# A change to a kernel

A Trainium2 kernel in raw Bass. Each change is traced through the code before it is run; then its result is given, and at the end why.

## The inputs

From the reference program:

~~~python
D_MODEL = 1024
BATCH = 1
SEQ = 256
DEPTH = 1
CONV_WIDTH = D_MODEL
CONV_K = 3
RWKV_HEAD = 64
RWKV_HEADS = D_MODEL // RWKV_HEAD
RWKV_WIDTH = RWKV_HEADS * RWKV_HEAD
DECAY_LORA = 64
AAA_LORA = 64
GATE_LORA = 160
N_EXPERTS = 32
TOP_K = 4
D_FF = D_MODEL
SWIGLU_ALPHA = 1.702
SWIGLU_LIMIT = 7.0
MOE_BLOCK = 256
NORM_EPS = 1e-5
GN_EPS = 64e-5
CONV_COLS = 3 * CONV_WIDTH
RWKV_COLS = 3 * RWKV_WIDTH + DECAY_LORA + AAA_LORA + GATE_LORA
GATE_COLS = 2 * D_MODEL
PROJ_COLS = CONV_COLS + RWKV_COLS + GATE_COLS
kernel_name = "hybrid_conv_rwkv7_moe_block"
_drawn_inputs = setup_inputs
def setup_inputs(seed: int = 0) -> dict:
    key = jax.random.key(seed)
    ks = jax.random.split(key, 24)
    L = DEPTH
    nrm = lambda k, shape, scale: jax.random.normal(k, shape, jnp.float32) * scale
    return {
        "x": nrm(ks[0], (BATCH, SEQ, D_MODEL), 1.0),
        "norm_mix_g": 1.0 + nrm(ks[1], (L, D_MODEL), 0.02),
        "w_in": nrm(ks[2], (L, D_MODEL, PROJ_COLS), D_MODEL ** -0.5),
        "conv_w": nrm(ks[3], (L, CONV_K, CONV_WIDTH), CONV_K ** -0.5),
        "shift_mu": jax.random.uniform(ks[4], (L, RWKV_COLS), jnp.float32),
        "decay_w0": jax.random.uniform(ks[5], (L, RWKV_WIDTH), jnp.float32, minval=-6.0, maxval=-1.0),
        "decay_w2": nrm(ks[6], (L, DECAY_LORA, RWKV_WIDTH), 0.1 * DECAY_LORA ** -0.5),
        "iclr_a0": nrm(ks[7], (L, RWKV_WIDTH), 0.5),
        "iclr_a2": nrm(ks[8], (L, AAA_LORA, RWKV_WIDTH), 0.1 * AAA_LORA ** -0.5),
        "gate_g2": nrm(ks[9], (L, GATE_LORA, RWKV_WIDTH), GATE_LORA ** -0.5),
        "k_k": 0.85 + nrm(ks[10], (L, RWKV_WIDTH), 0.02),
        "k_a": 1.0 + nrm(ks[11], (L, RWKV_WIDTH), 0.02),
        "r_k": nrm(ks[12], (L, RWKV_HEADS, RWKV_HEAD), 0.1),
        "ln_x_g": 1.0 + nrm(ks[13], (L, RWKV_WIDTH), 0.02),
        "ln_x_b": nrm(ks[14], (L, RWKV_WIDTH), 0.01),
        "w_out": nrm(ks[15], (L, D_MODEL, D_MODEL), D_MODEL ** -0.5),
        "norm_ffn_g": 1.0 + nrm(ks[16], (L, D_MODEL), 0.02),
        "router_w": nrm(ks[17], (L, D_MODEL, N_EXPERTS), D_MODEL ** -0.5),
        "router_b": nrm(ks[18], (L, N_EXPERTS), 0.01),
        "exp_w1": nrm(ks[19], (L, N_EXPERTS, D_MODEL, 2 * D_FF), D_MODEL ** -0.5),
        "exp_b1": nrm(ks[20], (L, N_EXPERTS, 2 * D_FF), 0.01),
        "exp_w2": nrm(ks[21], (L, N_EXPERTS, D_FF, D_MODEL), D_FF ** -0.5),
        "exp_b2": nrm(ks[22], (L, N_EXPERTS, D_MODEL), 0.01),
        "norm_final_g": 1.0 + nrm(ks[23], (D_MODEL,), 0.02),
    }
def setup_inputs(seed=0):
    import zlib
    import numpy as np
    out = dict(_drawn_inputs(seed))
    spreads = {}
    factors = {'decay_w2': 8.0,
     'k_k': 3.589,
     'k_a': 4.402,
     'ln_x_g': 3.316,
     'ln_x_b': 5.148,
     'exp_b1': 8.0,
     'exp_b2': 8.0,
     'norm_final_g': 2.9}
    for name, (base, spread) in spreads.items():
        noise = np.random.default_rng([zlib.crc32(name.encode()), seed]).standard_normal(out[name].shape)
        drawn = base * np.exp(spread * noise) if base else spread * noise
        out[name] = __import__('jax').numpy.asarray(drawn.astype(out[name].dtype))
    for name, factor in factors.items():
        out[name] = (out[name] * factor).astype(out[name].dtype)
    return out
~~~

## The kernel

This version passes the check below. Parts that the changes do not touch are left out, as marked.

~~~python
from contextlib import ExitStack
import numpy as np
import concourse.bass as bass
from concourse import mybir
ALU = mybir.AluOpType
ACT = mybir.ActivationFunctionType
F32 = mybir.dt.float32
BF16 = mybir.dt.bfloat16
I32 = mybir.dt.int32
U32 = mybir.dt.uint32
AX_X = mybir.AxisListType.X
P = 128
T = 256
D = 1024
TT = T // P
KT = D // P
HEAD = 64
E = 32
TOP = 4
CAP = 64
NORM_EPS, GN_EPS = 1e-5, 64e-5
ALPHA, LIMIT = 1.702, 7.0
KAPPA = float(np.exp(-0.5))
FAR = 1.0e4
COL_GB, COL_GC, COL_XIN = 0, D, 2 * D
COL_R, COL_K, COL_V = 3 * D, 4 * D, 5 * D
COL_LORA = 6 * D
LORA = 288
COL_GATE_CONV = COL_LORA + LORA
COL_GATE_RWKV = COL_GATE_CONV + D
CHUNK = 512
NCH = T // HEAD
CONSTS = [("ident", P), ("above", P), ("head_ones", P), ("ones", P), ("slot", P), ("expert", E), ("pick", E),
# ... lines 34 to 39 left out
NCONST = _n
PARAMS = [("norm_mix_g", 8), ("mu_r", 8), ("mu_k", 8), ("mu_v", 8), ("mu_lora", 3), ("w0", 8), ("a0", 8),
# ... lines 42 to 46 left out
NPAR = _n
# ... lines 48 to 63 left out
def build(nc, x, w_in, w_out, norm_ffn_g, norm_final_g, w2, a2, g2, router_w, router_b,
          exp_w1, exp_b1, exp_w2, exp_b2, params, consts, out):
    with ExitStack() as ctx:
        def sb(name, shape, dt=F32):
            return ctx.enter_context(nc.sbuf_tensor(name, shape, dt))
        def sem(name):
            return ctx.enter_context(nc.semaphore(name))
        ring = sb("ring", [P, 16, 2048])
# ... lines 72 to 76 left out
        XN, CS, SW, XI, TMP, BON, G = (arr(flat(i)) for i in (i_XN, i_CS, i_SW, i_XI, i_TMP, i_BON, i_G))
        Y = SW
        N_KEPT = NCONST - 144 - 2 * P
# ... lines 80 to 82 left out
        col = sb("col", [P, 64])
        spare = ring[:, 15]
        late = sb("late", [P, 400])
        hots = sb("hots", [P, TT * TOP * E])
# ... lines 87 to 94 left out
        dec = sb("dec", [P, KT, NCH - 1])
        gn = sb("gn", [P, 2, 4, KT])
        C = lambda n, w=P: cst[:, C_AT[n]:C_AT[n] + w]
        pc = lambda n, m, h=P: par[0:h, P_AT[n] + m:P_AT[n] + m + 1]
        ps = [ctx.enter_context(nc.psum_tensor(f"ps{i}", [P, 512], F32)) for i in range(8)]
        UNIT = KT * HEAD
        unit = lambda t, i: t[:, i * UNIT:(i + 1) * UNIT]
        mE, mAK, mRK, mRB = ([unit(t, c) for c in range(NCH)] for t in (ring[:, 11], flat(i_CS), flat(i_TMP), flat(i_GC)))
        temps = (flat(i_GB), spare, ring[:, 4], ring[:, 5])
        mAT, mA, mA2, mL = ([unit(t, i) for t in temps] for i in range(4))
        mS, mP, mPT = mAT, mA, mA2
        yt = [unit(flat(i_GB), i) for i in range(2)]
        sq = left1[:, 0:UNIT]
        gffn, gfin = flat(i_GB)[:, 1024:2048], flat(i_CS)[:, 0:1024]
        HG = (flat(i_CS)[:, 1024:2048], flat(i_GB)[:, 0:1024])
        const_in = sem("const_in")
        x_in = [sem(f"x_in{t}") for t in range(TT)]
        b1_in = sem("b1_in")
        factors_ready = sem("factors_ready")
        y_squared = sem("y_squared")
        y_var = sem("y_var")
        y_root = sem("y_root")
        y_normed = sem("y_normed")
        y_turned = sem("y_turned")
        lora_in = sem("lora_in")
        slot_in = [sem(f"slot_in{i}") for i in range(12)]
        xres_in = sem("xres_in")
        late_in = sem("late_in")
        h3_cast = sem("h3_cast")
        h3_left = sem("h3_left")
        group_in = [sem(f"group_in{i}") for i in range(4)]
        w2_half_in = [sem(f"w2_half_in{i}") for i in range(4)]
        gfin_in = sem("gfin_in")
        half_in = {(1, 1): sem("refill_half_in"), (3, 1): sem("last_half_in")}
        last_sum = sem("last_sum")
        scaled_on_pool = sem("scaled_on_pool")
        merged = sem("merged")
        y_gated = sem("y_gated")
        hs_copied = sem("hs_copied")
        const_rest = sem("const_rest")
        key_made = sem("key_made")
        factor_made = sem("factor_made")
        norm_max = sem("norm_max")
        norm_root = sem("norm_root")
        norm_inv = sem("norm_inv")
        norm_spread = sem("norm_spread")
        x_mixed = sem("x_mixed")
        conv_done = sem("conv_done")
        gb_mixed = sem("gb_mixed")
        scr_used = sem("scr_used")
        conv_added = sem("conv_added")
        bonus_made = sem("bonus_made")
        dve_chain = sem("dve_chain")
        act_chain = sem("act_chain")
        act_rms = sem("act_rms")
        dve_rms = sem("dve_rms")
        xt_ready = sem("xt_ready")
        xn_ready = sem("xn_ready")
        blk_done = sem("blk_done")
        blk_scaled = sem("blk_scaled")
        blk_shifted = sem("blk_shifted")
        blk_copied = sem("blk_copied")
        lora_act = sem("lora_act")
        lora_done = sem("lora_done")
        mu_in = sem("mu_in")
        lora_copied = sem("lora_copied")
        dve_step = sem("dve_step")
# ... lines 162 to 206 left out
        w_used = sem("w_used")
# ... lines 208 to 225 left out
        NIN = len(stream)
        LOADS = [0, 1, 2, 0, 1, 2, 0] + [1, 0] * 5 + [2, 1]
        def chunk(n):
            s = 2 * LOADS[n]
            return ring[:, s:s + 2, :].rearrange("p s c -> p (s c)").rearrange("p (k c) -> p k c", k=KT)
        def chunk_in(n):
            parts = [len(stream[i]) if i < NIN else 1 for i in range(n + 1) if LOADS[i] == LOADS[n]]
            return slot_in[2 * LOADS[n]], 16 * sum(parts)
        def buffer_before(n):
            return max(i for i in range(n) if LOADS[i] == LOADS[n])
        blocks = [(0, 0, P), (0, P, P), (0, 2 * P, 32)]
# ... lines 237 to 246 left out
        N_SHIFT, N_FIRST = 27, 19
        u_mix, scr = flat(i_G2)[:, 1536:1792], flat(i_G2)[:, 1792:2048]
        def bank_of(b):
            return ps[b % 4 if b < N_FIRST else b % 2]
        def block_of(kind, m):
            return kinds.index((kind, m))
        def copies(kind, m):
            return {"gate_rwkv": m, "gc": KT + 4 * (m // 2) + m % 2, "gate_conv": KT + 4 * (m // 2) + 2 + m % 2}[kind] + 1
        def blocks_until(n):
            return max(i for i, blk in enumerate(blocks) if blk[0] == n) + 1
        BANK_A, BANK_B = (2, 4, 6, 2), (3, 5, 7, 3)
        Z, U, S_, Y_, TURN_Y = 4, 5, 6, 7, (2, 3, 2, 3)
        MERGE_AT = ((0, 1, 1), (0, 0, 0), (0, 1, 1), (0, 1, 0))
        def flat_ring(i):
            return ring[:, i]
        def shifted(b):
            if b < 3:
                return XI[:, 1 + b, :]
            return (Kt, R, V)[(b - 3) // 8][:, (b - 3) % 8, :]
        GROUP = [8, 12, 4, 0]
        def group(u, j):
            return (3 * u + j) % 4
        def slot(u, k):
            return GROUP[group(u, k // 4)] + k % 4
        def visits(u, j):
            return sum(group(a, b) == group(u, j) for a in range(u + 1) for b in range(3) if (a, b) <= (u, j))
        HB = flat(i_XN).rearrange("p (t d) -> p t d", t=TT)
        HN = flat(i_CS).rearrange("p (t d) -> p t d", t=TT)
        HNT = arr(flat(i_XI))
# ... lines 276 to 310 left out
        def _(sp):
# ... lines 312 to 314 left out
            sp.dma_start(par[:], params).then_inc(const_in, 16)
            for n in range(NIN + 2):
                if n == NIN:
                    sp.wait_ge(dve_e[2], 11)
                    sp.wait_ge(dve_e[3], 11)
                elif n >= 3:
                    sp.wait_ge(blk_done, blocks_until(buffer_before(n)))
                s, _ = chunk_in(n)
                if n < NIN:
                    at = 0
                    for c0, width in stream[n]:
                        sp.dma_start(chunk(n)[:, :, at:at + width],
                                     w_in[0].rearrange("(k p) n -> p k n", p=P)[:, :, c0:c0 + width]).then_inc(s, 16)
                        at += width
                else:
                    c0 = (n - NIN) * CHUNK
                    sp.dma_start(chunk(n)[:, :, :],
                                 w_out[0].rearrange("(k p) n -> p k n", p=P)[:, :, c0:c0 + CHUNK]).then_inc(s, 16)
                if n == 1:
                    sp.dma_start(flat(i_GB)[0:64, 0:D], w2[0]).then_inc(lora_in, 16)
                    sp.dma_start(flat(i_GB)[64:128, 0:D], a2[0]).then_inc(lora_in, 16)
                    sp.dma_start(flat(i_GB)[:, D:2 * D], g2[0, 0:P]).then_inc(lora_in, 16)
                    tails = g2[0, P:P + 32].rearrange("r (h g c) -> r h g c", h=2, g=4)
                    for g in range(4):
                        sp.dma_start(flat(i_XI)[32 * g:32 * g + 32, 0:2 * P].rearrange("r (h c) -> r h c", h=2),
                                     tails[:, :, g, :]).then_inc(lora_in, 16)
                    sp.dma_start(left1[:, 0:NCONST - N_KEPT], consts[:, N_KEPT:NCONST]).then_inc(const_rest, 16)
                    sp.dma_start(cst[:, P:N_KEPT], consts[:, P:N_KEPT]).then_inc(const_rest, 16)
                if n == 2:
                    for s in range(3):
                        sp.dma_start(b1f[E * s:E * s + E, :], exp_b1[0]).then_inc(b1_in, 16)
                    for s in range(3):
                        sp.dma_start(b2f[E * s:E * s + E, :], exp_b2[0]).then_inc(b2_in, 16)
            def load_expert(e, it, u):
                for j in range(2):
                    if (u, j) in half_in:
                        rows_w1 = exp_w1[0, bass.ds(e, 1), 4 * P:8 * P, :].rearrange("a (p s) n -> p (a s) n", s=4)
                        for half, done in ((0, group_in[group(u, j)]), (1, half_in[u, j])):
                            sp.wait_ge(w_used, it * 12 + 6 + 2 * half)
                            g0 = GROUP[group(u, j)] + 2 * half
                            sp.dma_start(ring[:, g0:g0 + 2, :], rows_w1[:, 2 * half:2 * half + 2, :]).then_inc(done, 16)
                        continue
                    sp.wait_ge(w_used, it * 12 + 4 * j + 4)
                    src = exp_w1[0, bass.ds(e, 1), j * 4 * P:(j + 1) * 4 * P, :].rearrange(
                        "a (p s) n -> p (a s n)", s=4)
                    g = group(u, j)
                    dst = ring[:, GROUP[g]:GROUP[g] + 4, :].rearrange("p s n -> p (s n)")
                    sp.dma_start(dst, src).then_inc(group_in[g], 16)
                g = group(u, 2)
                for j in range(2):
                    sp.wait_ge(w_used, it * 12 + 2 * j + 10)
                    src = exp_w2[0, bass.ds(e, 1), j * 4 * P:(j + 1) * 4 * P, :].rearrange(
                        "a (p s) n -> p (a s n)", s=4)
                    dst = ring[:, GROUP[g] + 2 * j:GROUP[g] + 2 * j + 2, :].rearrange("p s n -> p (s n)")
                    sp.dma_start(dst, src).then_inc((group_in, w2_half_in)[j][g], 16)
            with sp.Fori(0, E // 4) as i:
                for u in range(4):
                    load_expert(i * 4 + u, i * 4 + u, u)
            sp.wait_ge(rounds_in, 1)
            n_rounds = sp.value_load(rounds[0:1, 0:1], min_val=1, max_val=4)
            with sp.If(n_rounds > 1):
                with sp.Fori(1, n_rounds) as r:
                    with sp.Fori(0, E // 4) as i:
                        for u in range(4):
                            load_expert(i * 4 + u, r * E + i * 4 + u, u)
            with sp.Else():
                sp.nop()
            for t in range(TT):
                sp.wait_ge(out_ready, t + 1)
                sp.dma_start(out[0, t * P:(t + 1) * P, :], HB[:, t, :]).then_inc(out_done, 16)
            sp.wait_ge(out_done, 16 * TT)
        @block.tensor
        def _(pe):
            mm = nc.tensor.matmul
            pe.wait_ge(const_in, 32)
            pe.wait_ge(xt_ready, 2)
            xs = ring[:, 11]
            for k in range(KT):
                if k >= 4:
                    pe.wait_ge(xn_ready, k - 3)
                for t in range(TT):
                    last = nc.tensor.transpose(ps[k % 4][:, t * P:(t + 1) * P],
                                               xs[:, t * D + k * P:t * D + (k + 1) * P], C("ident"))
                last.then_inc(xt_done, 1)
            def bank_free(b):
                if b < 4:
                    pe.wait_ge(xn_ready, KT)
                elif b < N_FIRST:
                    pe.wait_ge(blk_shifted, b - 3)
                else:
                    kind, m = kinds[b - 2]
                    if kind == "shifted":
# ... lines 407 to 409 left out
                    elif kind == "gb":
                        pe.wait_ge(gb_mixed, m + 1)
                    else:
                        pe.wait_ge(blk_copied, copies(kind, m))
            def project(b):
                n, c0, width = blocks[b]
                bank_free(b)
                s, v = chunk_in(n)
                pe.wait_ge(s, v)
                for k in range(KT):
                    for g in range(4 if width == 32 else 1):
                        last = mm(bank_of(b)[width * g:width * g + width, 0:T], chunk(n)[:, k, c0:c0 + width], XN[:, k, :],
                                  start=k == 0, stop=k == KT - 1)
                last.then_inc(blk_done, 1)
            def lora_bank_free(i):
                if i >= 4:
                    pe.wait_ge(lora_copied, i - 3)
                return ps[4 + i % 4][:, 0:T]
            def decay_and_iclr(m):
                if m == 0:
                    pe.wait_ge(lora_in, 16 * 7)
                    pe.wait_ge(lora_act, 3)
                cs = slice(m * P, (m + 1) * P)
                for q in range(2):
                    r = slice(64 * q, 64 * q + 64)
                    mm(lora_bank_free(2 * m + q), flat(i_GB)[r, cs], XI[r, 1, :], start=True, stop=True).then_inc(lora_done, 1)
            def gate_lora(m0):
                pe.wait_ge(dve_step, 2)
                for m in range(m0, m0 + 4):
                    mm(lora_bank_free(2 * KT + m), flat(i_GB)[:, D + m * P:D + (m + 1) * P], XI[:, 2, :], start=True, stop=False)
                for m in range(m0, m0 + 4):
                    r = slice(32 * (m % 4), 32 * (m % 4) + 32)
                    mm(ps[4 + m % 4][:, 0:T], flat(i_XI)[r, (m // 4) * P:(m // 4 + 1) * P], XI[r, 3, :],
                       start=False, stop=True).then_inc(lora_done, 1)
            def head_sums(src, banks):
                for i, b in enumerate(banks):
                    last = mm(ps[b][:, :], C("head_ones"), src[:, 512 * i:512 * i + 512], start=True, stop=True)
                last.then_inc(pe_sum, 1)
            def norm_sums():
                pe.wait_ge(const_rest, 32)
                pe.wait_ge(lora_copied, 2 * KT)
                pe.wait_ge(key_made, KT)
                for m in range(KT):
                    last = mm(ps[4][:, 0:T], norm_pick[:, 14 - 2 * m:14 - 2 * m + P], TMP[:, m, :],
                              start=m == 0, stop=m == KT - 1)
                last.then_inc(pe_sum, 1)
            def norm_to_features():
                pe.wait_ge(norm_inv, 1)
                for i in range(2):
                    for g in range(4):
                        r = slice(32 * g, 32 * g + 32)
                        last = mm(ps[4 + g][:, T * i:T * i + T], norm_at[r, P * i:P * i + P], nrm[r, :],
                                  start=True, stop=True)
                last.then_inc(norm_spread, 1)
# ... lines 464 to 474 left out
            def bonus_sums():
                pe.wait_ge(lora_copied, 3 * KT)
                pe.wait_ge(dve_step, 4)
                head_sums(flat(i_BON), (4, 5, 6, 7))
# ... lines 479 to 481 left out
            def go(*units):
                for m in range(KT):
                    for q in range(2):
                        for bank, a, b_, swap, opens, closes, done in units:
                            o = ps[bank][rows(q ^ swap), cols(m)]
                            if opens is None:
                                last = mm(o, a(q, m), b_(q, m), start=True, stop=True)
                            else:
                                last = mm(o, a(q, m), b_(q, m), start=opens and m == 0, stop=closes, skip_group_check=True)
                            if m == KT - 1 and q == 1:
                                last.then_inc(done, 1)
            def whole(bank, a, b_, swap, done):
                return bank, a, b_, swap, None, None, done
            heads = lambda t, c, swap=0: (lambda q, m: t[rows(q ^ swap), m, toks(c)])
# ... lines 496 to 498 left out
            def lane_free(c):
                if c == 0:
                    pe.wait_ge(dve_step, 3)
                elif c < 3:
                    pe.wait_ge(hs_copied, 2 * c)
                else:
                    pe.wait_ge(dve_e[0], 11)
            def upper(c):
                lane_free(c)
                return whole(BANK_A[c], heads(AA, c), heads(KK, c), 0, pe_e[c])
            def lower(c):
                lane_free(c)
                return whole(BANK_B[c], heads(KK, c), heads(AA, c), 0, pe_e[c])
            def factor(c, i, a, b_):
                if i == 0:
                    pe.wait_ge(dve_step, 5)
                    pe.wait_ge(dve_e[c], 2)
                    pe.wait_ge(act_e[c], 1)
                elif i <= 3:
                    pe.wait_ge(dve_f[c], i)
                else:
                    pe.wait_ge(act_f[c], i - 3)
                if i == 3:
                    pe.wait_ge(dve_step, 6)
                return whole(BANK_B[c], a, b_, 1, pe_f[c])
# ... lines 524 to 529 left out
            def square(c):
                pe.wait_ge(dve_e[c], 2)
                return whole(BANK_A[c], mat(mAT[c]), mat(mA[c]), 0, pe_e[c])
            def series(c, h):
                if h == 0:
                    pe.wait_ge(act_e[c], 2)
                    pe.wait_ge(e1_made[c], 1)
                else:
                    pe.wait_ge(dve_e[c], 2 + h)
                return whole(BANK_A[c], mat(mA2[c]), mat(mS[c] if h else mE[c]), 0, pe_e[c])
            def turn_e(c, lv):
                pe.wait_ge(dve_e[c], 5 + 2 * lv)
                return whole(BANK_A[c], mat(mE[c]), const("ident64"), MERGE_AT[c][lv], pe_e[c])
            def corner(c, lv):
                pe.wait_ge(dve_e[c], 5 + 2 * lv)
                if lv == 0:
                    pe.wait_ge(act_e[c], 1)
                    pe.wait_ge(act_f[c], 3)
                return whole(BANK_B[c], mat(mL[c]), mat(mE[c]), MERGE_AT[c][lv], pe_e[c])
            def joined(c, lv):
                pe.wait_ge(act_e[c], 3 + lv)
                pe.wait_ge(dve_e[c], 6 + 2 * lv)
                at = MERGE_AT[c][lv]
                return whole(BANK_A[c], mat(mPT[c], at), mat(mP[c], at), 0, pe_e[c])
            def z_values(c):
                pe.wait_ge(dve_f[c], 2)
                pe.wait_ge(act_f[c], 1)
                if c:
                    pe.wait_ge(z_taken, c)
                else:
                    pe.wait_ge(dve_e[1], 11)
                return Z, mat(mAK[c], 1), heads(V, c, 1), 0, True, c == 0, z_opened if c else z_done
            def z_state(c):
                pe.wait_ge(z_opened, c)
                pe.wait_ge(s_taken, c)
                return Z, heads(KK, c), state(c), 0, False, True, z_done
            def u_product(c):
                pe.wait_ge(dve_e[c], 11)
                if c:
                    pe.wait_ge(u_taken, c)
                pe.wait_ge(z_taken, c + 1)
                return whole(U, mat(mE[c]), mat(zb), 1, u_made)
            def y_values(c):
                pe.wait_ge(dve_f[c], 3)
                pe.wait_ge(act_f[c], 1)
                if c:
                    pe.wait_ge(y_normed, c)
                else:
                    pe.wait_ge(dve_e[2], 11)
                return Y_, mat(mRK[c], 1), heads(V, c, 1), 1, True, False, y_opened
            def y_state(c):
                pe.wait_ge(y_opened, c + 1)
                pe.wait_ge(s_taken, c)
                return Y_, heads(R, c), state(c), 1, False, False, y_carried
            def y_u(c):
                if c:
                    pe.wait_ge(y_carried, c)
                pe.wait_ge(dve_f[c], 1)
                pe.wait_ge(u_taken, c + 1)
                return Y_, mat(mRB[c], 1), mat(ub, 1), 1, False, True, y_made
            def s_values(c):
                pe.wait_ge(act_f[c], 3)
                if c:
                    pe.wait_ge(s_taken, c)
                else:
                    pe.wait_ge(dve_e[2], 11)
                return S_, heads(Kt, c, 1), heads(V, c, 1), 0, True, False, s_opened
            def s_keep(c):
                pe.wait_ge(s_opened, c + 1)
                pe.wait_ge(s_taken, c)
                return S_, const("ident64"), state(c), 0, False, False, s_kept
            def s_u(c):
                if c:
                    pe.wait_ge(s_kept, c)
                pe.wait_ge(act_f[c], 2)
                pe.wait_ge(u_taken, c + 1)
                return S_, heads(AA, c, 1), mat(ub, 1), 0, False, True, s_made
            def turn_y(c):
                pe.wait_ge(y_normed, c + 1)
                if c >= 2:
                    pe.wait_ge(y_gated, c - 1)
                else:
                    pe.wait_ge(dve_e[3], 11)
                return whole(TURN_Y[c], mat(yt[c % 2], 1), const("ident64", 1), 0, y_turned)
# ... lines 614 to 731 left out
            OUT = ((4, 5), (0, 1))
            def out_product(t, half, k0, n=4):
                s, v = chunk_in(NIN + half)
                pe.wait_ge(s, v)
                for k in range(k0, k0 + n):
                    if t + half == 0:
                        pe.wait_ge(conv_added, k + 1)
                    last = mm(ps[OUT[t][half]][:, :], Y[:, k, t * P:(t + 1) * P], chunk(NIN + half)[:, k, :],
                              start=k == 0, stop=k == KT - 1)
                return last
            def turn_hb(t):
                pe.wait_ge(dve_h, 1 + 2 * t)
                if t == 0:
                    pe.wait_ge(y_gated, NCH)
                for k in range(KT):
                    last = nc.tensor.transpose(ps[(2, 6)[t] + k // 4][:, (k % 4) * P:(k % 4) * P + P],
                                               HB[:, t, k * P:(k + 1) * P], C("ident"))
                    if k % 4 == 3:
                        last.then_inc(pe_h, 1)
            def route(t, half):
                if half == 0:
                    pe.wait_ge(hnt_half, t + 1)
                else:
                    pe.wait_ge(act_h, 2 + 2 * t)
                for k in range(4 * half, 4 * half + 4):
                    last = mm(ps[4 + t][:, 0:E], HNT[:, k, t * P:(t + 1) * P], rw[:, k, :],
                              start=k == 0, stop=k == KT - 1)
                return last
# ... lines 760 to 785 left out
            def every_fourth(k):
                return slice(4 * P * (k // 4) + k % 4, 4 * P * (k // 4 + 1), 4)
            def gather():
                for k in range(KT):
                    for t in range(TT):
                        for s in range(3):
                            last = mm(ps[6][:, k * CAP:(k + 1) * CAP], H3[:, t, s, every_fourth(k)],
                                      sel[:, t, :], start=t + s == 0, stop=t + s == 3)
                last.then_inc(gathered, 1)
            def combine(count):
                pe.wait_ge(y_ready, count)
                for t in range(TT):
                    for half in range(2):
                        last = mm(ps[2 * t + half][:, :], gts[64 * half:64 * half + 64, t * P:(t + 1) * P],
                                  yb[64 * half:64 * half + 64, :], start=False, stop=False, skip_group_check=True)
                last.then_inc(combined, 1)
            pe.wait_ge(h3_cast, 3)
            pe.wait_ge(sel_ready, 1)
            pe.wait_ge(sel1f_ready, 1)
            for k in range(KT):
                o = ps[6][:, k * CAP:(k + 1) * CAP]
                for s in range(3):
                    mm(o, H3[:, 0, s, every_fourth(k)], sel[:, 0, :], start=s == 0, stop=False)
                last = mm(o, HN[:, 1, every_fourth(k)], sel1f, start=False, stop=True)
            last.then_inc(gathered, 1)
            def expert(r, i, u):
                it = r * E + i * 4 + u
                turn_no = r * (E // 4) + i
                pe.wait_ge(u_free, it + 1)
                pe.wait_ge(oh_ready, it + 1)
                for part in range(2):
                    for half in range(2):
                        last = mm(ps[4 + part][64 * half:64 * half + 64, :], oh[:, :],
                                  b1s[0:3 * E, part * D + half * 512:part * D + half * 512 + 512],
                                  start=True, stop=False)
                last.then_inc(b1_used, 1)
                pe.wait_ge(xe_ready, it + 1)
                for k in range(8):
                    if k == 6 and (u, 1) in half_in:
                        pe.wait_ge(half_in[u, 1], turn_no * 16 + 16)
                    if k % 4 == 0:
                        pe.wait_ge(group_in[group(u, k // 4)], turn_no * 48 + 16 * visits(u, k // 4))
                    for part in range(2):
                        for half in range(2):
                            last = mm(ps[4 + part][64 * half:64 * half + 64, :], xe[:, k * CAP:(k + 1) * CAP],
                                      ring[:, slot(u, k), part * D + half * 512:part * D + half * 512 + 512],
                                      start=False, stop=k == 7)
                    last.then_inc(w_used, 1)
                combine(it + 1)
                pe.wait_ge(sel_ready, it + 2)
                if u == 0:
                    pe.wait_ge(h3_cast, 3 * TT)
                gather()
                pe.wait_ge(act_ready, it + 1)
                for c in range(4):
                    last = nc.tensor.transpose(ps[4][:, c * P:(c + 1) * P], actb[:, every_fourth(c)], C("ident"))
                last.then_inc(act_turned, 1)
                pe.wait_ge(gsel_ready, (it + 1) * 2)
                for t in range(TT):
                    last = nc.tensor.transpose(ps[7][:, t * P:(t + 1) * P], gsel[:, t, :], C("ident"))
                last.then_inc(gate_turned, 1)
                pe.wait_ge(gt_ready, it + 2)
                for half in range(2):
                    last = mm(ps[7][64 * half:64 * half + 64, :], oh[:, :], b2s[:, half * 512:half * 512 + 512],
                              start=True, stop=False)
                last.then_inc(b2_used, 1)
                pe.wait_ge(at_ready, it + 1)
                for j in range(4):
                    if j == 0:
                        pe.wait_ge(group_in[group(u, 2)], turn_no * 48 + 16 * visits(u, 2))
                    if j == 2:
                        pe.wait_ge(w2_half_in[group(u, 2)], turn_no * 16 + 16)
                    for i in range(2):
                        k = 2 * j + i
                        lhs = actT[:, (k % 4) * P + (k // 4) * CAP:(k % 4) * P + (k // 4) * CAP + CAP]
                        for half in range(2):
                            last = mm(ps[7][64 * half:64 * half + 64, :], lhs,
                                      ring[:, slot(u, 8 + j), i * D + half * 512:i * D + half * 512 + 512],
                                      start=False, stop=k == 7)
                    last.then_inc(w_used, 1)
            pe.wait_ge(rounds_in, 1)
            n_rounds = pe.value_load(rounds[0:1, 0:1], min_val=1, max_val=4)
            with pe.Fori(0, n_rounds) as r:
                with pe.Fori(0, E // 4) as i:
                    for u in range(4):
                        expert(r, i, u)
# ... lines 872 to 878 left out
        def _(act):
# ... lines 880 to 896 left out
            act.wait_ge(dve_rms, 3)
            def take_lora(i, dst, bias=None):
                act.wait_ge(lora_done, i + 1)
                o, src = dst[:, i // 2 % KT if i < 2 * KT else i % KT, :], ps[4 + i % 4][:, 0:T]
                if bias is None:
                    af(o, src, ACT.Copy).then_inc(lora_copied, 1)
                else:
                    af(o, src, ACT.Sigmoid, bias=bias).then_inc(lora_copied, 1)
            def scaled(b):
                h = P if b == 2 else blocks[b][2]
                act.wait_ge(blk_done, b + 1)
                af(shifted(b), bank_of(b)[0:h, 0:T], ACT.Copy, scale=inv[0:h, b:b + 1]).then_inc(blk_scaled, 1)
            act.dma_start(rw, router_w[0].rearrange("(k p) e -> p k e", p=P)).then_inc(late_in, 16)
# ... lines 910 to 912 left out
            def take_key(m):
                act.wait_ge(blk_shifted, 4 + m)
                af(KK[:, m, :], Kt[:, m, :], ACT.Copy, scale=pc("k_k", m))
                af(TMP[:, m, :], Kt[:, m, :], ACT.Square, scale=pc("k_k", m)).then_inc(key_made, 1)
            def key_factor(m):
                act.wait_ge(lora_copied, 2 * m + 2)
                af(G[:, m, :], AA[:, m, :], ACT.Identity, scale=pc("k_a", m), bias=inv[:, 27 + m:28 + m]).then_inc(factor_made, 1)
# ... lines 920 to 948 left out
            def gate_factor(m):
                b = block_of("gate_rwkv", m)
                if m:
                    act.wait_ge(scr_used, m)
                act.wait_ge(blk_done, b + 1)
                af(scr, bank_of(b)[:, 0:T], ACT.Sigmoid).then_inc(blk_copied, 1)
            def take_gc(m):
                b = block_of("gc", m)
                if m:
                    act.wait_ge(conv_done, m)
                act.wait_ge(blk_done, b + 1)
                af(u_mix, bank_of(b)[:, 0:T], ACT.Copy).then_inc(blk_copied, 1)
            def gate_conv(m):
                b = block_of("gate_conv", m)
                act.wait_ge(scr_used, KT + m)
                act.wait_ge(blk_done, b + 1)
                af(scr, bank_of(b)[:, 0:T], ACT.Sigmoid).then_inc(blk_copied, 1)
            def take_bonus(i):
                act.wait_ge(pe_sum, 2)
                af(flat(i_BON)[:, 512 * i:512 * i + 512], ps[4 + i][:, :], ACT.Copy).then_inc(hs_copied, 1)
            toks = lambda c: slice(HEAD * c, HEAD * c + HEAD)
            by_m = lambda t: t.rearrange("p (m n) -> p m n", m=KT)
            def lower(c):
                act.wait_ge(dve_e[c], 2)
                af(mL[c], ps[BANK_B[c]][:, :], ACT.Copy).then_inc(act_e[c], 1)
            def square(c):
                act.wait_ge(pe_e[c], 3)
                af(mA2[c], ps[BANK_A[c]][:, :], ACT.Copy).then_inc(act_e[c], 1)
            def turn_e(c, lv):
                act.wait_ge(pe_e[c], 7 + 3 * lv)
                af(mPT[c], ps[BANK_A[c]][:, :], ACT.Copy).then_inc(act_e[c], 1)
            def turned(c, i, dst):
                act.wait_ge(pe_f[c], 4 + i)
                af(dst[:, :, toks(c)], by_m(ps[BANK_B[c]][:, :]), ACT.Copy).then_inc(act_f[c], 1)
            def take_z(c):
                act.wait_ge(z_done, c + 1)
                af(zb, ps[Z][:, :], ACT.Copy).then_inc(z_taken, 1)
            def take_u(c):
                if c:
                    act.wait_ge(y_made, c)
                act.wait_ge(u_made, c + 1)
                af(ub, ps[U][:, :], ACT.Copy).then_inc(u_taken, 1)
            def square_y(c):
                if c:
                    act.wait_ge(y_var, c)
                act.wait_ge(y_made, c + 1)
                af(sq, ps[Y_][:, :], ACT.Square).then_inc(y_squared, 1)
            def root_y(c):
                act.wait_ge(y_var, c + 1)
                af(gn[:, c % 2, 2, :], gn[:, c % 2, 1, :], ACT.Sqrt, scale=1.0 / HEAD,
                   bias=col[:, 31:32]).then_inc(y_root, 1)
# ... lines 1000 to 1085 left out
            for t in range(TT):
                act.dma_start(HB[:, t, :], x[0, t * P:(t + 1) * P, :]).then_inc(xres_in, 16)
            def root_of_squares(t, src, dst, squared, ready, n, signal):
                act.wait_ge(ready, n)
                af(squared[:, t, :], HB[:, t, :], ACT.Square, accum_out=col[:, src + t:src + t + 1]).then_inc(act_chain, 1)
                squares[0] += 1
                act.wait_ge(act_chain, squares[0])
                af(col[:, dst + t:dst + t + 1], col[:, src + t:src + t + 1], ACT.Sqrt, scale=1.0 / D,
                   bias=col[:, 30:31]).then_inc(signal, 1)
            squares = [0]
            GC_rows = flat(i_GC).rearrange("p (t d) -> p t d", t=TT)
            def part(s_, t):
                if s_ == 0:
                    act.wait_ge(dve_h, 2 + 2 * t)
                else:
                    act.wait_ge(h3_left, 2 * t + s_)
                af(H3[:, t, s_, :], HN[:, t, :] if s_ == 0 else h3tmp[t], ACT.Copy).then_inc(h3_cast, 1)
            def take_hb(t):
                act.wait_ge(pe_h, 2 * t + 2)
                af(HNT[:, 4:8, t * P:(t + 1) * P],
                   ps[(2, 6)[t] + 1][:, :].rearrange("p (k n) -> p k n", k=4), ACT.Copy).then_inc(act_h, 1)
# ... lines 1107 to 1125 left out
            with act.Fori(0, n_rounds) as r:
                with act.Fori(0, E) as e:
                    it = r * E + e
                    act.wait_ge(glu_ready, it + 1)
                    af(sig, glu, ACT.Sigmoid, scale=ALPHA).then_inc(sig_ready, 1)
                    act.wait_ge(gathered, it + 2)
                    af(xe, ps[6][:, :], ACT.Copy).then_inc(xe_ready, 1)
                    act.wait_ge(act_turned, it + 1)
                    af(actT, ps[4][:, :], ACT.Copy).then_inc(at_ready, 1)
            af(gn[:, 0, 0, 0:1], col[:, 31:32], ACT.Sqrt)
# ... lines 1136 to 1138 left out
        def _(pool):
# ... lines 1140 to 1142 left out
            def first_e(c):
                pool.wait_ge(dve_e[c], 1)
                ptt(by_m(mE[c]), by_m(mAT[c]), C("ident64", 64).unsqueeze(1).to_broadcast([P, KT, HEAD]),
                    ALU.add).then_inc(e1_made[c], 1)
# ... lines 1147 to 1193 left out
            def left(t, s_):
                pool.wait_ge(h3_cast, 3 * t + s_ + 1)
                ptt(h3tmp[t], HN[:, t, :] if s_ == 0 else h3tmp[t], H3[:, t, s_, :], ALU.subtract).then_inc(h3_left, 1)
            left(0, 0)
            left(0, 1)
# ... lines 1199 to 1208 left out
        def _(v):
            tt, ts, stt, cp = nc.vector.tensor_tensor, nc.vector.tensor_scalar, nc.vector.scalar_tensor_tensor, nc.vector.tensor_copy
            linked = [0]
            def link(ins):
                linked[0] += 1
                ins.then_inc(dve_chain, 1)
                v.wait_ge(dve_chain, linked[0])
            def per_feature(name, n=T):
                return par[:, P_AT[name]:P_AT[name] + KT].unsqueeze(2).to_broadcast([P, KT, n])
            def root_mean(src, dst, signal):
                ts(col[:, dst:dst + 2], col[:, src:src + 2], 1.0 / D, NORM_EPS, ALU.mult, ALU.add).then_inc(signal, 1)
            nc.vector.memset(col[:, 30:31], NORM_EPS)
            link(nc.vector.memset(col[:, 31:32], GN_EPS))
# ... lines 1222 to 1237 left out
            def shift(b):
                h = P if b == 2 else blocks[b][2]
                mu = (pc("mu_lora", b, h) if b < 2 else col[:, 40:41]) if b < 3 else pc(("mu_k", "mu_r", "mu_v")[(b - 3) // 8], (b - 3) % 8)
                v.wait_ge(blk_scaled, b + 1)
                o = shifted(b)
                stt(o[:, 1:T], bank_of(b)[0:h, 0:T - 1], mu, o[:, 1:T], ALU.mult, ALU.add).then_inc(blk_shifted, 1)
            def bonus(m):
                v.wait_ge(blk_shifted, 12 + m)
                stt(BON[:, m, :], R[:, m, :], pc("r_k", m), Kt[:, m, :], ALU.mult, ALU.mult).then_inc(bonus_made, 1)
            def receptance(m):
                v.wait_ge(bonus_made, m + 1)
                v.wait_ge(act_step, 2)
                return tt(R[:, m, :], R[:, m, :], TMP[:, m, :], ALU.mult)
# ... lines 1251 to 1263 left out
            v.wait_ge(pe_sum, 1)
            ts(nrm, ps[4][:, 0:T], 1e-24, None, ALU.max).then_inc(norm_max, 1)
            link(tt(cs3, cs3, cm[:].rearrange("p m c -> p (m c)").unsqueeze(2).to_broadcast([P, NCH * KT, HEAD]), ALU.subtract))
            link(tt(SW, CS, SW, ALU.subtract))
# ... lines 1268 to 1306 left out
            def gate_factor(m):
                v.wait_ge(blk_copied, copies("gate_rwkv", m))
                tt(G[:, m, :], G[:, m, :], scr, ALU.mult).then_inc(scr_used, 1)
            def mix(m):
                b = block_of("xin", m)
                v.wait_ge(blk_copied, copies("gc", m))
                v.wait_ge(blk_done, b + 1)
                tt(u_mix, u_mix, bank_of(b)[:, 0:T], ALU.mult).then_inc(x_mixed, 1)
            def convolve(m):
                v.wait_ge(x_mixed, m + 1)
                link(ts(XI[:, m, :], u_mix, pc("conv2", m), None, ALU.mult))
                link(stt(XI[:, m, 1:], u_mix[:, 0:T - 1], pc("conv1", m), XI[:, m, 1:], ALU.mult, ALU.add))
                stt(XI[:, m, 2:], u_mix[:, 0:T - 2], pc("conv0", m), XI[:, m, 2:], ALU.mult, ALU.add).then_inc(conv_done, 1)
            def gate_in(m):
                b = block_of("gb", m)
                v.wait_ge(conv_done, m + 1)
                v.wait_ge(blk_done, b + 1)
                tt(XI[:, m, :], XI[:, m, :], bank_of(b)[:, 0:T], ALU.mult).then_inc(gb_mixed, 1)
            def gate_conv(m):
                v.wait_ge(gb_mixed, m + 1)
                v.wait_ge(blk_copied, copies("gate_conv", m))
                tt(XI[:, m, :], XI[:, m, :], scr, ALU.mult).then_inc(scr_used, 1)
            def add_conv(m):
                v.wait_ge(scr_used, KT + m + 1)
                v.wait_ge(merged, NCH)
                tt(Y[:, m, :], Y[:, m, :], XI[:, m, :], ALU.add).then_inc(conv_added, 1)
            by_m = lambda t: t.rearrange("p (m n) -> p m n", m=KT)
            mask = lambda n: C(n, 64).unsqueeze(1).to_broadcast([P, KT, HEAD])
            toks = lambda c: slice(HEAD * c, HEAD * c + HEAD)
            def masked(dst, bank, name, made):
                tt(by_m(dst), by_m(ps[bank][:, :]), mask(name), ALU.mult).then_inc(made, 1)
            def upper(c):
                v.wait_ge(pe_e[c], 1)
                masked(mAT[c], BANK_A[c], "above8", dve_e[c])
            def lower(c):
                v.wait_ge(pe_e[c], 2)
                masked(mA[c], BANK_B[c], "below8", dve_e[c])
            def f_rb(c):
                v.wait_ge(pe_f[c], 1)
                masked(mRB[c], BANK_B[c], "above_eq64", dve_f[c])
            def f_ak(c):
                v.wait_ge(pe_f[c], 2)
                masked(mAK[c], BANK_B[c], "above64", dve_f[c])
            def f_rk(c):
                v.wait_ge(pe_f[c], 3)
                masked(mRK[c], BANK_B[c], "above_eq64", dve_f[c])
            def series(c, h):
                v.wait_ge(e1_made[c], 1)
                v.wait_ge(pe_e[c], 4 + h)
                tt(mE[c] if h == 2 else mS[c], mE[c], ps[BANK_A[c]][:, :], ALU.add).then_inc(dve_e[c], 1)
            def corner(c, lv):
                v.wait_ge(pe_e[c], 8 + 3 * lv)
                masked(mP[c], BANK_B[c], ("pair8", "pair16", "pair32")[lv], dve_e[c])
            def joined(c, lv):
                v.wait_ge(pe_e[c], 9 + 3 * lv)
                tt(mE[c], mE[c], ps[BANK_A[c]][:, :], ALU.add).then_inc(dve_e[c], 1)
            def advance(c):
                v.wait_ge(s_made, c + 1)
                v.wait_ge(act_step, 4)
                fade = dec[:, :, c:c + 1].to_broadcast([P, KT, HEAD])
                tt(st[:, (c + 1) % 2], by_m(ps[S_][:, :]), fade, ALU.mult).then_inc(s_taken, 1)
            stat = lambda c, i: gn[:, c % 2, i, :]
            def variance(c):
                v.wait_ge(y_squared, c + 1)
                nc.vector.tensor_reduce(stat(c, 1), by_m(sq), AX_X, ALU.add).then_inc(y_var, 1)
            def normed(c):
                v.wait_ge(y_root, c + 1)
                link(nc.vector.reciprocal(stat(c, 3), stat(c, 2)))
                if c >= 2:
                    v.wait_ge(y_turned, c - 1)
                tt(by_m(yt[c % 2]), by_m(ps[Y_][:, :]), stat(c, 3).unsqueeze(2).to_broadcast([P, KT, HEAD]),
                   ALU.mult).then_inc(y_normed, 1)
            def gate(c):
                v.wait_ge(y_turned, c + 1)
                v.wait_ge(factors_ready, 3)
                tt(Y[:, :, toks(c)], by_m(ps[TURN_Y[c]][:, :]), G[:, :, toks(c)], ALU.mult).then_inc(y_gated, 1)
            def merge(c):
                v.wait_ge(y_gated, c + 1)
                v.wait_ge(factors_ready, 2)
                tt(Y[:, :, toks(c)], Y[:, :, toks(c)], BON[:, :, toks(c)], ALU.add).then_inc(merged, 1)
# ... lines 1387 to 1523 left out
            OUT = ((4, 5), (0, 1))
# ... lines 1525 to 1556 left out
            def pick_rows(e):
                tt(sel[:], C("slot", CAP).unsqueeze(1).to_broadcast([P, TT, CAP]),
                   rk[:, :, bass.ds(e, 1)].to_broadcast([P, TT, CAP]), ALU.is_equal).then_inc(sel_ready, 1)
            def pick_gates(e):
                for t in range(TT):
                    ts(gsel[:, t, :], C("slot"), rk[:, t, bass.ds(e, 1)], gw[:, t, bass.ds(e, 1)],
                       ALU.is_equal, ALU.mult).then_inc(gsel_ready, 1)
            def pick_bias(e):
                ts(oh[:], C("ones", CAP)[0:3 * E], cst[0:3 * E, bass.ds(e + C_AT["pick"], 1)], None,
                   ALU.mult).then_inc(oh_ready, 1)
            pick_rows(0)
            ts(sel1f, C("slot", CAP), rk[:, 1, 0:1], None, ALU.is_equal).then_inc(sel1f_ready, 1)
            pick_bias(0)
            link(nc.vector.tensor_reduce(cnt[:, 4:5], ps[7][:, 2 * E:3 * E], AX_X, ALU.max))
# ... lines 1571 to 1587 left out
            with v.Fori(0, n_rounds) as r:
                with v.Fori(0, E) as e:
                    it = r * E + e
                    v.wait_ge(gathered, it + 1)
                    pick_rows(e + 1)
                    v.wait_ge(w_used, it * 12 + 24)
                    ts(glu, ps[4][:, :], LIMIT, None, ALU.min).then_inc(glu_ready, 1)
                    ts(lin, ps[5][:, :], LIMIT, -LIMIT, ALU.min, ALU.max).then_inc(u_free, 1)
                    v.wait_ge(u_free, it + 2)
                    v.wait_ge(glu_ready, it + 1)
                    stt(lin, lin, 1.0, glu, ALU.add, ALU.mult).then_inc(lin_ready, 1)
                    v.wait_ge(sig_ready, it + 1)
                    v.wait_ge(lin_ready, it + 1)
                    tt(actb, lin, sig, ALU.mult).then_inc(act_ready, 1)
                    v.wait_ge(gate_turned, it + 1)
                    v.wait_ge(combined, it + 1)
                    cp(gts, ps[7][:, 0:T]).then_inc(gt_ready, 1)
                    pick_gates(e + 1)
                    v.wait_ge(b2_used, it + 1)
                    pick_bias(e + 1)
                    v.wait_ge(w_used, it * 12 + 28)
                    cp(yb, ps[7][:, :]).then_inc(y_ready, 1)
                v.wait_ge(sel_ready, (r + 1) * E + 1)
                v.wait_ge(gsel_ready, (r + 1) * (2 * E) + 2)
                ts(rk[:], rk[:], -float(CAP), None, ALU.add).then_inc(round_ready, 1)
                v.wait_ge(round_ready, r + 1)
            v.wait_ge(gfin_in, 16)
# ... lines 1615 to 1622 left out
            for t in range(TT):
                v.wait_ge(act_h, 6 + t)
                link(nc.vector.reciprocal(col[:, 22 + t:23 + t], col[:, 20 + t:21 + t]))
                if t:
                    v.wait_ge(scaled_on_pool, 1)
                ts(HB[:, t, :], HG[t], col[:, 22 + t:23 + t], None, ALU.mult).then_inc(out_ready, 1)
_DIRECT = ["x", "w_in", "w_out", "norm_ffn_g", "norm_final_g", "decay_w2", "iclr_a2", "gate_g2", "router_w",
           "router_b", "exp_w1", "exp_b1", "exp_w2", "exp_b2"]
def kernel(**inputs):
# ... lines 1632 to 1643 left out
    args = [nc.dram_tensor(f"in_{n}", a.shape, mybir.dt.from_np(a.dtype), kind="ExternalInput").ap()
            for n, a in arrays.items()]
    args.append(nc.dram_tensor("out_0", (1, T, D), F32, kind="ExternalOutput").ap())
# ... lines 1647 to 1650 left out
~~~

## The check

Each version is built for the chip and then run in the instruction-level simulator with its race detector on. The run must end, and the outputs must be finite and agree with the reference within bounds. A version can fail by a data race, a semaphore race, a deadlock, NaN or inf, wrong values, a read of memory that it has not written, or a refusal by the build. The simulator fills memory that was never written with NaN and refuses most reads of bytes that still belong to an earlier tile. The race detector takes semaphore waits and drains, with what follows from them, as order. Queue order serves between TensorE's matmuls and transposes, except in the row-tile case below; on another engine it does not order a compute instruction's write after an earlier compute instruction's read, whatever the distance. It also counts as data races, when nothing orders them, two engines on one PSUM bank and 32-partition quadrant, reads included; two matmuls from different row tiles of one tiling mode into one bank and quadrant; and two Pool instructions in which different Q7 cores both read or both write the same 16 partitions, the cores being counted from each operand's start partition. A wait on an engine's compute instruction covers its earlier compute instructions. Most reads of SBUF or PSUM bytes last written under another tensor's name are refused, padding included.

## Change 1, to the kernel above

~~~diff
--- before.py
+++ after.py
@@ -125,7 +125,7 @@
         group_in = [sem(f"group_in{i}") for i in range(4)]
         w2_half_in = [sem(f"w2_half_in{i}") for i in range(4)]
         gfin_in = sem("gfin_in")
-        half_in = {(1, 1): sem("refill_half_in"), (3, 1): sem("last_half_in")}
+        half_in = {(1, 0): sem("second_half_in"), (1, 1): sem("refill_half_in"), (3, 1): sem("last_half_in")}
         last_sum = sem("last_sum")
         scaled_on_pool = sem("scaled_on_pool")
         merged = sem("merged")
@@ -345,29 +345,49 @@
                         sp.dma_start(b1f[E * s:E * s + E, :], exp_b1[0]).then_inc(b1_in, 16)
                     for s in range(3):
                         sp.dma_start(b2f[E * s:E * s + E, :], exp_b2[0]).then_inc(b2_in, 16)
-            def load_expert(e, it, u):
-                for j in range(2):
+            def load_w1(e, u, j, half=None):
+                src = exp_w1[0, bass.ds(e, 1), j * 4 * P:(j + 1) * 4 * P, :]
+                g = group(u, j)
+                if half is None:
+                    dst = ring[:, GROUP[g]:GROUP[g] + 4, :].rearrange("p s n -> p (s n)")
+                    sp.dma_start(dst, src.rearrange("a (p s) n -> p (a s n)", s=4)).then_inc(group_in[g], 16)
+                else:
+                    g0 = GROUP[g] + 2 * half
+                    rows_w1 = src.rearrange("a (p s) n -> p (a s) n", s=4)
+                    sp.dma_start(ring[:, g0:g0 + 2, :], rows_w1[:, 2 * half:2 * half + 2, :]).then_inc(
+                        half_in[u, j] if half else group_in[g], 16)
+            def load_w2(e, u, j):
+                g = group(u, 2)
+                src = exp_w2[0, bass.ds(e, 1), j * 4 * P:(j + 1) * 4 * P, :].rearrange(
+                    "a (p s) n -> p (a s n)", s=4)
+                dst = ring[:, GROUP[g] + 2 * j:GROUP[g] + 2 * j + 2, :].rearrange("p s n -> p (s n)")
+                sp.dma_start(dst, src).then_inc((group_in, w2_half_in)[j][g], 16)
+            def load_expert(e, it, u, first_j=0):
+                for j in range(first_j, 2):
                     if (u, j) in half_in:
-                        rows_w1 = exp_w1[0, bass.ds(e, 1), 4 * P:8 * P, :].rearrange("a (p s) n -> p (a s) n", s=4)
-                        for half, done in ((0, group_in[group(u, j)]), (1, half_in[u, j])):
-                            sp.wait_ge(w_used, it * 12 + 6 + 2 * half)
-                            g0 = GROUP[group(u, j)] + 2 * half
-                            sp.dma_start(ring[:, g0:g0 + 2, :], rows_w1[:, 2 * half:2 * half + 2, :]).then_inc(done, 16)
-                        continue
-                    sp.wait_ge(w_used, it * 12 + 4 * j + 4)
-                    src = exp_w1[0, bass.ds(e, 1), j * 4 * P:(j + 1) * 4 * P, :].rearrange(
-                        "a (p s) n -> p (a s n)", s=4)
-                    g = group(u, j)
-                    dst = ring[:, GROUP[g]:GROUP[g] + 4, :].rearrange("p s n -> p (s n)")
-                    sp.dma_start(dst, src).then_inc(group_in[g], 16)
-                g = group(u, 2)
+                        for half in range(2):
+                            sp.wait_ge(w_used, it * 12 + 4 * j + 2 + 2 * half)
+                            load_w1(e, u, j, half)
+                    else:
+                        sp.wait_ge(w_used, it * 12 + 4 * j + 4)
+                        load_w1(e, u, j)
                 for j in range(2):
                     sp.wait_ge(w_used, it * 12 + 2 * j + 10)
-                    src = exp_w2[0, bass.ds(e, 1), j * 4 * P:(j + 1) * 4 * P, :].rearrange(
-                        "a (p s) n -> p (a s n)", s=4)
-                    dst = ring[:, GROUP[g] + 2 * j:GROUP[g] + 2 * j + 2, :].rearrange("p s n -> p (s n)")
-                    sp.dma_start(dst, src).then_inc((group_in, w2_half_in)[j][g], 16)
-            with sp.Fori(0, E // 4) as i:
+                    load_w2(e, u, j)
+            sp.wait_ge(w_used, 4)
+            load_w1(0, 0, 0)
+            sp.wait_ge(w_used, 8)
+            load_w1(0, 0, 1)
+            load_w2(0, 0, 1)
+            sp.wait_ge(blk_done, len(blocks))
+            load_w1(1, 1, 0, 0)
+            sp.wait_ge(w_used, 16)
+            load_w2(0, 0, 0)
+            load_w1(1, 1, 0, 1)
+            load_expert(1, 1, 1, 1)
+            for u in range(2, 4):
+                load_expert(u, u, u)
+            with sp.Fori(1, E // 4) as i:
                 for u in range(4):
                     load_expert(i * 4 + u, i * 4 + u, u)
             sp.wait_ge(rounds_in, 1)
@@ -821,8 +841,8 @@
                 last.then_inc(b1_used, 1)
                 pe.wait_ge(xe_ready, it + 1)
                 for k in range(8):
-                    if k == 6 and (u, 1) in half_in:
-                        pe.wait_ge(half_in[u, 1], turn_no * 16 + 16)
+                    if k % 4 == 2 and (u, k // 4) in half_in:
+                        pe.wait_ge(half_in[u, k // 4], turn_no * 16 + 16)
                     if k % 4 == 0:
                         pe.wait_ge(group_in[group(u, k // 4)], turn_no * 48 + 16 * visits(u, k // 4))
                     for part in range(2):
~~~

### Trace

1. Hunks, in order.
- `half_in` gains key (1, 0), a new semaphore `second_half_in`.
- `load_expert` is split into `load_w1` (whole or half) and `load_w2`. The half path now covers any (u, j), with waits `it * 12 + 4 * j + 2 + 2 * half`.
- The first four experts are loaded outside the loop in a hand-written order, and the loop becomes `sp.Fori(1, E // 4)`. Ring slots 0 to 15, `group_in`, `w2_half_in`, `half_in`, `w_used` and `blk_done` are involved.
- On PE the half wait moves from k == 6 alone to k % 4 == 2, keyed by (u, k // 4).

2. Slot map. GROUP is [8, 12, 4, 0] and group(u, j) = (3u + j) % 4.
- u=0: groups 0, 1, 2, so slots 8-11, 12-15, 4-7.
- u=1: groups 3, 0, 1, so 0-3, 8-11, 12-15.
- u=2: groups 2, 3, 0.
- u=3: groups 1, 2, 3.

Vector waits `w_used, it * 12 + 24` after the w1 products, of which there are 8 per expert. So w_used stands at 16 before expert 0, then reaches 24 and 28. Where those first 16 increments come from is left out.

3. Are the static pieces a complete and single set for experts 0 to 3?
- Expert 0: w1 j=0, w1 j=1, w2 j=1, w2 j=0. All four are present.
- Expert 1: (1,0) half 0, (1,0) half 1, then `load_expert(1, 1, 1, 1)` gives (1,1) in two halves and both w2 pieces.
- Experts 2 and 3 go through `load_expert(u, u, u)`.
- The loop then covers i = 1 to 7, experts 4 to 31.

Nothing is doubled or missed. Later rounds still start at i = 0.

4. Do the data and shapes agree? The old half path had rows 4P:8P fixed; the new `src` takes `j * 4 * P:(j + 1) * 4 * P`, so (1,0) reads rows 0:512. `rows_w1` is [128, 4, 2048], its half is [128, 2, 2048], and `ring[:, g0:g0 + 2, :]` is the same shape. Row 4p+s goes to slot s, as in the whole load and as `every_fourth(k)` expects. Partition is dim 0 on the SBUF side, so the access pattern is sound.

5. Semaphore totals for the new key. (1,0) half 0 raises group_in[3] by 16 and half 1 raises `half_in[1, 0]` by 16.
- PE at u=1, k=0 waits group_in[3] at turn_no*48 + 16*1.
- At k=2 it waits half_in[1, 0] at turn_no*16 + 16.
- At k=6 it waits half_in[1, 1], as before.
- At u=3, k=2 the key (3, 0) is absent and no wait is issued; that load is whole.

Group 3 is visited by (1,0), (2,1) and (3,2), 16 each, so 48 per turn. The counts fit.

6. Can two DMAs on one semaphore be in flight together? Group 3: (2,1) is issued after w_used 32, when expert 1 has done k=0 to 3, which needed both halves. (3,2) waits 46, expert 2's k=5. The next (1,0), at it=5, waits 62: 16 + 36 = 52 before expert 3, 60 after its w1, 62 after two w2 steps, past its group_in wait. Group 2: w2 j=0 of expert 0 raises group_in[2], while j=1 goes to w2_half_in[2], whose PE wait is at j == 2. Order between those two does not matter. The Trainium skill's page "DMA: Bandwidth & Descriptors" warns against two in-flight DMAs sharing one count, and no pair here does.

7. Steady-state overwrite of (1,0): half 0 at it=5 writes slots 0 and 1 after 62. Expert 3's w2 products j=0 and 1 read exactly those two slots and bring 61 and 62. Half 1 waits 64, after slots 2 and 3. At it=29: base 16 + 27*12 = 340, plus 8 + 2 = 350 = 29*12 + 2. Closed.

8. First-trip waits through `load_expert`.
- (1,1) halves: 18 and 20, expert 0's k=1 and k=3, reading slots 8-9 and 10-11.
- w2 of expert 1: 22 and 24, slots 12-13 and 14-15.
- Expert 2 j=0: 28, expert 0's w2 done on slots 4-7; j=1: 32; w2: 34 and 36.
- Expert 3: 40, then 42 and 44, then 46 and 48.

Each matches the last reader of its slots.

9. Slots 4-5 and 2-3 on the first trip. w_out sits in chunk 17, LOADS 2, slots 4-5, and chunk 18, LOADS 1, slots 2-3. The new code loads both destinations only after w_used 16. Previously 10 sufficed for slots 4-5 and 16 for slots 0-3, so these waits are equal or stronger.

10. Slots 0-1 move from w_used 16 to `blk_done, len(blocks)`. Who uses slots 0-1 last? The list LOADS has 7 + 10 + 2 = 19 entries; index 16 is 0, and indices 17 and 18 are 2 and 1. So the last chunk in slots 0-1 is input chunk 16, and no w_out goes there. `project` increments blk_done on its last matmul, and all of a block's reads precede it on PE. len(blocks) therefore covers every read of chunk 16, and its loads landed before PE read it. Printed scratch in the ring is slots 4, 5, 11 and 15 (`temps`, `mE`, `xs`), not 0 or 1. `flat_ring` has no printed use, and the placement of the `flat(i_...)` arrays is left out; no printed line puts anything in 0-1 after the projections.

11. Slots 6-7 move from w_used 12 to 8. The printed lines do not name the tenant of 6-7. Group 0 contains slot 11, that is `mE`, whose last reader is `u_product(3)`; group 0 is released at 4, so the release at 8 lies at least after the last U product. If 6-7 held a recurrence operand, most of its reads precede that point; an array read by the final gate or merge would need a later release. Whether the release at 8 covers it is on left-out lines. This stays the riskiest spot, without a printed fault.

12. Deadlock: SP waits 4, 8, blk_done, 16, in that order. The chunk and w_out loads were all issued earlier, so blk_done can reach its total without SP. Expert 0 on PE starts only after the pre-increments, and its w2 is issued at 16, which needs none of the new loads. Expert 1's half 1 is issued before SP waits for 18. No cycle.

13. Neighbours and removed waits. The waits 10, 12 and 16 of the first pass are replaced by 8, 16, blk_done and 16. The loaded bytes are all written under the name `ring`, before their PE reads. No SBUF is added, only one semaphore.

14. Weighing: counts, shapes, indices and reuse waits agree over the first trips, the later turns and the later rounds. The riskiest new accesses are the early writes to slots 6-7 and to 0-1. The latter is closed by `sp.wait_ge(blk_done, len(blocks))`, the former only by the release at 8, whose position is unseen. The forecast is a pass; if it fails, a data race on those slots is the likely form.

Verdict before the run: it passes the check (chance of passing: 70 in 100).

### Result

The version passed the check. It also gave the right result on a Trainium2 chip.

## Why change 1 passed

A near version failed with a data race:

~~~text
RaceCondition: Single-core race (core 0)
WRITE(ring) without proper synchronization with prior op READ(ring) which is PE instruction #2501, but this WRITE is only synchronized with PE instructions through #2500. The current op is SDMA packets on HWDGE queue of SP (qSPDynamicHW) engines 0,1,2,3,4,5,6,7,8,9,10,11,12,13,14,15 (#49 on engine 0).
Prior Instruction I-3411 :  PE Matmult wait:S[slot_in0]>=192 out=[dt.float32@ps1_set:[[512, 128], [1, 256]]] in=[dt.float32@work_set:[[14336, 128], [1, 256]], dt.float32@ring_set+128:[[32768, 128], [1, 128]]] start_tensor_calc=True stop_tensor_calc=False tile_size=(128, 128) tile_position=(0, 0) 
[cut]
~~~

From that version to this one:

~~~diff
--- before.py
+++ after.py
@@ -380,4 +380,5 @@
             load_w1(0, 0, 1)
             load_w2(0, 0, 1)
+            sp.wait_ge(blk_done, len(blocks))
             load_w1(1, 1, 0, 0)
             sp.wait_ge(w_used, 16)
~~~

The place most easily broken is the early load of slots 0-1. In the kernel before the change expert 1's first w1 block waited `w_used` 1 * 12 + 4 = 16. The change issues its first half after only `w_used` 8 and a wait on `blk_done`. Those slots still hold an input chunk: `LOADS[16]` is 0, and 17 and 18 (w_out) go to slots 4-5 and 2-3, so the last tenant of 0-1 is input chunk 16, read by `project`. `sp.wait_ge(blk_done, len(blocks))` waits for the last matmul of the last projection block, hence for every such read.

The near version lacks that one line. Its message shows a `WRITE(ring)` from SP's queue, ordered only through PE #2500, against a matmul #2501. That matmul waits `slot_in0` >= 192, takes its stationary operand from `ring_set+128` and writes 256 columns of `ps1`: the first k step of a `project` block with c0 = 128 in its chunk. The writing DMA is not named, but the bytes read lie in slot 0. Of the expert loads the first into slot 0 is `load_w1(1, 1, 0, 0)`, directly after the missing wait, and the next one waits for `w_used` 32. So `w_used` 8 does not cover the last projections.

The deciding rule comes from the check and the message: a DMA overwrite of bytes that another engine's instruction reads needs a semaphore wait that covers the last reader. Where the last reader is printed, the remaining reuse waits match it.

The trace in hindsight. Step 10 decided it: it found chunk 16 as the last tenant of slots 0-1 and closed the write with the `blk_done` wait, the very line whose absence raced.

Step 12 is false in "its w2 is issued at 16": `load_w2(0, 0, 1)` is issued after `w_used` 8, and only `load_w2(0, 0, 0)` after 16. The no-cycle finding stands.

The other numbers recount correctly, among them 18, 20, 22, 24, 28 and 62, 64, 350.

Step 11 rested on left-out lines: neither the tenant of slots 6-7 nor the place of the eighth `w_used` increment is printed, and its U-product argument leaned on the passing release at 4. Step 10 left the `flat(i_...)` placement open. The pass settles both doubts for the checker; the chip run gave the right result.

To carry over. When a prefetch into a reused buffer is moved earlier than its old release count, find the buffer's last tenant from the load schedule and check that a wait covers that tenant's last read, since a count that frees neighbouring slots need not free this one.
